# A change to a kernel

A Trainium2 kernel in raw Bass. Each change is traced through the code before it is run; then its result is given, and at the end why.

## The inputs

From the reference program:

~~~python
D_MODEL = 2048
BATCH = 1
SEQ = 256
DEPTH = 1
CHUNK = 64
HEAD_DIM = 128
SWA_Q_HEADS = 8
SWA_KV_HEADS = 2
WINDOW = 128
WINDOW_CHUNKS = WINDOW // CHUNK
SB_HEADS = 8
SB_BLOCK = 128
DN_HEADS = 8
DN_CONV = 4
SWA_Q_W = SWA_Q_HEADS * HEAD_DIM
SWA_KV_W = SWA_KV_HEADS * HEAD_DIM
SB_W = SB_HEADS * HEAD_DIM
DN_W = DN_HEADS * HEAD_DIM
IN_WIDTHS = (SWA_Q_W, SWA_KV_W, SWA_KV_W,
             SB_W, SB_W, SB_W,
             3 * DN_W, DN_HEADS, DN_HEADS, DN_W,
             D_MODEL, D_MODEL, D_MODEL)
N_IN = sum(IN_WIDTHS)
N_GROUPS = 4
EXPERTS_PER_GROUP = 8
N_EXPERTS = N_GROUPS * EXPERTS_PER_GROUP
TOP_K = 2
D_EXPERT = 512
MOE_BLOCK = 128
PLE_DIM = 256
kernel_name = "hybrid_swa_stickbreak_gdn_hiermoe"
~~~

The reference program's inputs, by name, type and shape:

~~~text
x: float32 [1, 256, 2048]
p: float32 [1, 1, 256, 256]
mix_norm: float32 [1, 2048]
w_in: float32 [1, 2048, 14864]
swa_q_norm: float32 [1, 128]
swa_k_norm: float32 [1, 128]
swa_sinks: float32 [1, 8]
sb_q_norm: float32 [1, 128]
sb_k_norm: float32 [1, 128]
dn_conv: float32 [1, 4, 3072]
dn_a_log: float32 [1, 8]
dn_dt_bias: float32 [1, 8]
dn_out_norm: float32 [1, 128]
w_branch_a: float32 [1, 1024, 2048]
w_branch_b: float32 [1, 1024, 2048]
w_branch_c: float32 [1, 1024, 2048]
w_out: float32 [1, 2048, 2048]
ffn_norm: float32 [1, 2048]
w_group: float32 [1, 2048, 4]
b_group: float32 [1, 4]
w_router: float32 [1, 2048, 32]
b_router: float32 [1, 32]
w_e_gate: float32 [1, 32, 2048, 512]
w_e_up: float32 [1, 32, 2048, 512]
w_e_down: float32 [1, 32, 512, 2048]
ple_norm: float32 [1, 2048]
w_ple_gate: float32 [1, 2048, 2048]
w_ple_proj: float32 [1, 256, 2048]
~~~

## The kernel

This version passes the check below. Parts that the changes do not touch are left out, as marked.

~~~python
import concourse.bass as bass
from concourse import mybir
from contextlib import ExitStack
F32 = mybir.dt.float32
F32R = mybir.dt.float32r
I32 = mybir.dt.int32
ALU = mybir.AluOpType
ACT = mybir.ActivationFunctionType
AX = mybir.AxisListType
ds = bass.ds
P = 128
D = 2048
KT = D // P
S = 256
# ... lines 15 to 23 left out
NE, NG, EPG = 32, 4, 8
DE = 512
WIN = 32
NSLOT = 2 * S
# ... lines 28 to 30 left out
BIG = 1e30
F_NGC, F_BETA, F_BEG, F_KD, F_SINK, F_CONV = 0, 2, 4, 6, 8, 9
NF = 21
SMALL = 20
EXP_LN_SET = 6
PAIRS, PRO = 4, 4
NG_U, NU = 72, 88
def gate_units(i):
    return range(4) if i == 0 else range(6 * i - 2, 6 * i + 2)
def branch_units(i):
    return range(6 * i + 8, 6 * i + 10) if i < 11 else range(70, 72)
def out_units(n):
    return range(NG_U + 4 * n, NG_U + 4 * n + 4)
FIRST = 17
TRANSPOSE_AT = (26, 44, 62, 73)
PL_PIECE = (0, 1, 3, 4)
CHUNK_BANK = (0, 1, 2, 3, 4, 5, 0, 1)
ACC_BANK = (6, 4, 2, 0)
CHUNK_ORDER = (0, 1, 4, 5, 2, 3, 6, 7)
def hybrid_trunk(nc, x, p, mix_norm, w_in, swa_q_norm, swa_k_norm, swa_sinks, sb_q_norm, sb_k_norm, dn_conv,
                 dn_a_log, dn_dt_bias, dn_out_norm, w_branch_a, w_branch_b, w_branch_c, w_out, ffn_norm, w_group,
                 b_group, w_router, b_router, w_e_gate, w_e_up, w_e_down, ple_norm, w_ple_gate, w_ple_proj, out):
    ctx = ExitStack()
    with ctx:
        def sb(name, shape, dt=F32):
            return ctx.enter_context(nc.sbuf_tensor(name, shape, dt))
# ... lines 57 to 63 stand in the diff
        base.update(x3T_in=("xnT_in", 8))
        for b in range(PAIRS):
            base[f"ufull{b}"] = (f"full{b}", 16 * (1 + 2 * NH))
        base["u_hi"], base["u_lo"] = ("w_hi", PRO + 8 * NH), ("v_lo", 4 * NH + 1)
        for b in PL_PIECE:
            base[f"plfull{b}"] = (f"mfull{b}", 16 * (NE // 2 if b < 2 else NE))
        def sem(name):
            name = base.get(name, (name, 0))[0]
            if name not in sems:
                sems[name] = ctx.enter_context(nc.semaphore(name))
            return sems[name]
        def event(name, n):
            name, before = base.get(name, (name, 0))
            return sem(name), n + before
        ring_at = -(-nc.sbuf_base // 32) * 32
        ring = sb("ring", [P, 24576])
        x_tok_at = -(-nc.sbuf_base // 32) * 32
        x_tok = sb("x_tok", [P, TT, D])
        xnT_at = -(-nc.sbuf_base // 32) * 32
        xnT = sb("xnT", [P, KT, S])
        mo_at = -(-nc.sbuf_base // 32) * 32
        mo = sb("mo", [P, 10240])
        hp_at = -(-nc.sbuf_base // 32) * 32
        hp = sb("hp", [P, 4096])
        outs = mo[:, 4096:10240].rearrange("p (b h s) -> p b h s", b=3, h=NH)
        Gb = hp[:, 0:2048].rearrange("p (h s) -> p h s", h=NH)
# ... lines 90 to 102 left out
        za, sp = tmp(384), tmp(384)
# ... lines 104 to 111 left out
        abw, abT = r_dn[:, 0:S], r_dn[:, S:2 * S]
# ... lines 113 to 116 left out
        raw_dn = sb("raw_dn", [P, 3, 3 + S])
# ... lines 118 to 130 left out
        ident, ones, nones, negL, upper = (sb(n, [P, P]) for n in ("ident", "ones", "nones", "negL", "upper"))
# ... lines 132 to 135 left out
        iota = sb("iota", [P, NSLOT + WIN])
        ioi = xnT[:, :, :].rearrange("p t s -> p (t s)")[:, 0:NSLOT + WIN].bitcast(I32)
        wr = sb("wr", [P, KT, NG + NE])
        lg = sb("lg", [P, TT, NG + NE])
        desc = sb("desc", [P, NG + NE])
        rt = raw_dn[:, :, :].rearrange("p a b -> p (a b)")[:, 0:768].rearrange("p (i t e) -> p i t e", i=12, t=TT)
        rsm = sb("rsm", [P, 16, TT])
        thr = sb("thr", [NE, 8])
        cntb, nwb = raw_sb[0:NE, 0, 0:P], raw_sb[0:NE, 0, P:S]
        cmp8 = sb("cmp8", [NE, 8])
        posw = sb("posw", [P, 4, NE])
        jobs = sb("jobs", [1, 3, NE], I32)
# ... lines 148 to 150 left out
        lT = raw_sb[0:NG + NE, 1, :]
# ... lines 152 to 155 left out
        swT = tail[:, 768:1024].rearrange("p (t s) -> p t s", t=TT)
        hh, hT, eg = tail[:, 1024:1152], tail[:, 1152:1280], tail[:, 1280:1408]
        ysb = raw_dn[:, :, :].rearrange("p a b -> p (a b)")[:, 0:512]
# ... lines 159 to 180 left out
        m_flat = [ring[:, 4096 * i:4096 * i + 4096].rearrange("p (a n) -> p a n", a=1) for i in range(6)]
        m_flat += [xnT[:, :, :].rearrange("p t s -> p (t s)").rearrange("p (a n) -> p a n", a=1),
                   mo[:, 4096:8192].rearrange("p (a n) -> p a n", a=1)]
        m_gu = [m_flat[i][:, 0, :].rearrange("p (t n) -> p t n", t=8) for i in range(8)]
# ... lines 185 to 190 left out
        bank = [ctx.enter_context(nc.psum_tensor(f"bank{i}", [P, 512], F32)) for i in range(8)]
# ... lines 192 to 201 left out
        weg_v = w_e_gate.rearrange("a e (p t) n -> p (a e) (t n)", p=P)
        weu_v = w_e_up.rearrange("a e (p t) n -> p (a e) (t n)", p=P)
# ... lines 204 to 212 left out
        def _(sp):
            sp.dma_start(x_tok[:], x.rearrange("a (t p) n -> p (a t) n", p=P)).then_inc(sem("x_in"), 16)
            sp.dma_start(ng[:], mix_norm.rearrange("a (t p) -> p (a t)", p=P)).then_inc(sem("ng_in"), 16)
            for s, c in enumerate((SWK, SWK + P)):
                sp.dma_start(slot[s], w_in_v[:, :, c:c + P]).then_inc(sem(f"full{s}"), 16)
# ... lines 218 to 233 left out
            assert len(small) == SMALL
            for s, c in enumerate((SWV, SWV + P)):
                sp.dma_start(slot[2 + s], w_in_v[:, :, c:c + P]).then_inc(sem(f"full{2 + s}"), 16)
            for s in range(8):
                sp.wait_ge(*event("tile_mm", s + 1))
                sp.dma_start(slot[s % PAIRS], w_in_v[:, :, ds(tile_cols(s, 0), P)]).then_inc(sem(f"full{s % PAIRS}"), 16)
            with sp.Fori(1, NH) as h:
                for s in range(8):
                    sp.wait_ge(*event("tile_mm", 8 * h + s + 1))
                    sp.dma_start(slot[s % PAIRS], w_in_v[:, :, ds(tile_cols(s, 1) + (h - 1) * P, P)])\
                        .then_inc(sem(f"full{s % PAIRS}"), 16)
            def unit_load(u):
                if u < PAIRS:
                    sp.wait_ge(*event("tile_mm", 8 * NH + u + 1))
                else:
                    sp.wait_ge(*event("unit_mm", u - PAIRS + 1))
                if u >= NG_U:
                    n, k = (u - NG_U) // 4, 4 * ((u - NG_U) % 4)
                    of = w_out_v[:, k:k + 4, 512 * n:512 * n + 512]
                else:
                    for i in range(12):
                        n, b = i // 3, i % 3
                        if u in gate_units(i):
                            k = 4 * (u - gate_units(i)[0])
                            of = w_in_v[:, k:k + 4, GATE + b * D + 512 * n:GATE + b * D + 512 * n + 512]
                        if u in branch_units(i):
                            k = 4 * (u - branch_units(i)[0])
# ... lines 261 to 266 stand in the diff
                    return sp.dma_start(m_flat[i], weu_v[:, ds(e, 1), (i - 2) * 4096:(i - 2) * 4096 + 4096])
                return sp.dma_start(m_down[i - 4], wed_v[:, ds(e, 1), 2 * (i - 4):2 * (i - 4) + 2, :])
            for u in range(NU):
                unit_load(u)
                if u == 74:
                    for j in range(TT):
                        sp.dma_start(pin[:, j, :], p.rearrange("l a (t p) n -> p (l a t) n", p=P)[:, j, :])\
                            .then_inc(sem("p_in"), 16)
                    sp.wait_ge(*event("unit_mm", gate_units(11)[3] + 1))
                    sp.dma_start(x_tok[:], x.rearrange("a (t p) n -> p (a t) n", p=P)).then_inc(sem("x_in"), 16)
                if u in (78, 80):
                    i = 4 + (u - 78) // 2
                    sp.wait_ge(*event("mT_lo", 8))
                    expert_piece(i, 0).then_inc(sem(f"mfull{i}"), 16)
                if u in (82, 84):
                    i = (u - 82) // 2
                    sp.wait_ge(*event("unit_mm", NG_U))
                    expert_piece(i, 1, 1).then_inc(sem(f"mfull{i + 6}"), 16)
            for i in (0, 2, 1, 3):
                sp.wait_ge(*event("unit_mm", NU - 2 + 2 * (i % 2)))
                expert_piece(i, 0).then_inc(sem(f"mfull{i}"), 16)
            sp.dma_start(wpp, wpp_v).then_inc(sem("wpp_in"), 16)
            sp.wait_ge(*event("jobs", 1))
            def blocks_before(e):
                return sp.value_load(jobs[0:1, 1, ds(e, 1)], min_val=1, max_val=64)
            def later_pieces(h, odd):
                e = 2 * h + odd
                if not (isinstance(h, int) and h == 0):
                    before = blocks_before(e - 1)
                    for i in range(2):
                        sp.wait_ge(*event(f"mused{i}", before))
                        expert_piece(i, e, odd).then_inc(sem(f"mfull{i + 6 * odd}"), 16)
                before = blocks_before(e)
                for i in range(2, 6):
                    sp.wait_ge(*event(f"mused{i}" if i < 5 else "y_mm", before))
                    expert_piece(i, e).then_inc(sem(f"mfull{i}"), 16)
            later_pieces(0, 1)
            with sp.Fori(1, NE // 2) as h:
                for odd in range(2):
                    later_pieces(h, odd)
            before = blocks_before(NE - 1)
            blocks = before + sp.value_load(jobs[0:1, 0, NE - 1:NE], min_val=0, max_val=7) + 1
            for u in range(NPL):
                if u < 4:
                    sp.wait_ge(*event(f"mused{PL_PIECE[u]}", before if u < 2 else blocks))
# ... lines 312 to 322 left out
        def _(pool):
            sel_ = pool.affine_select
            pool.iota(ioi, pattern=[[1, NSLOT + WIN]], base=0, channel_multiplier=0)
            pool.memset(ident[:], 0.0)
            pool.memset(ones[:], 1.0)
# ... lines 328 to 331 left out
            pool.drain()
# ... lines 333 to 336 left out
            sel_(out=upper[:], in_=ones[:], compare_op=ALU.is_gt, fill=0.0, base=0, pattern=[[1, P]], channel_multiplier=-1)
# ... lines 338 to 342 left out
            sel_(out=cumc, in_=ones[:], compare_op=ALU.is_ge, fill=0.0, base=0, pattern=[[1, P]], channel_multiplier=-1)
            sel_(out=sufc, in_=ones[:], compare_op=ALU.is_gt, fill=0.0, base=0, pattern=[[-1, P]], channel_multiplier=1)
            pool.drain()
            pool.memset(masksw[CH:P, 1, CH:P], -BIG)
            pool.drain()
            pool.memset(masksw[0:CH, 0, CH:P], -BIG)
            pool.memset(masksw[0:CH, 2, CH:P], -BIG)
            pool.drain()
            pool.memset(masksw[:, 1, 0:CH], -BIG)
            pool.tensor_scalar(desc[:, 0:NG], iota[:, 0:NG], -1.0, float(NG), ALU.mult, ALU.add)
            pool.tensor_scalar(desc[:, NG:NG + NE], iota[:, 0:NE], -1.0, float(NE), ALU.mult, ALU.add)
            pool.tensor_scalar(thr[:], iota[0:NE, 0:8], float(WIN), float(WIN), ALU.mult, ALU.add)
            pool.drain().then_inc(sem("consts"), 1)
            def lo(p, t):
                pool.wait_ge(*event("w_hi", t + 1))
                pool.tensor_tensor(wl[p][:], slot[p], wh[p][:], ALU.subtract).then_inc(sem("w_lo"), 1)
            lo(0, 0)
            for i in range(8):
                t, k = i // 4, 4 * (i % 4)
                pool.wait_ge(*event("x_hi", i + 1))
                pool.tensor_tensor(xl[:, k:k + 4, t * P:t * P + P], xnT[:, k:k + 4, t * P:t * P + P],
                                   xh[:, k:k + 4, t * P:t * P + P], ALU.subtract).then_inc(sem("x_lo"), 1)
            lo(1, 1)
            pool.wait_ge(*event("small_in", 16 * SMALL))
            pool.tensor_copy(abh[:], abw)
            pool.drain()
            pool.tensor_tensor(abl[:], abw, abh[:], ALU.subtract).then_inc(sem("ab_parts"), 1)
            def lo_pieces(p, t):
                pool.wait_ge(*event("w_hi", t + 1))
                for k in range(0, KT, 4):
                    i = pool.tensor_tensor(wl[p][:, k:k + 4, :], slot[p][:, k:k + 4, :], wh[p][:, k:k + 4, :], ALU.subtract)
                i.then_inc(sem("w_lo"), 1)
            for s in range(1, 8, 2):
                lo_pieces(s % PAIRS, s + PRO)
            with pool.Fori(1, NH) as h:
# ... lines 378 to 383 stand in the diff
            pe.wait_ge(*event("ident", 1))
            def transposes(src, ready, evac, base):
                for i in range(8):
                    t, k = i // 4, 4 * (i % 4)
                    if i % 4 == 0:
                        pe.wait_ge(*event(ready, base // 4 + t + 1))
                    if i >= 4:
                        pe.wait_ge(*event(evac, base + i - 3))
                    for j in range(4):
                        m = pe.transpose(bank[2 + i % 4][:, j * P:j * P + P], src(t, k + j), ident[:])
                    m.then_inc(sem(evac + "_in"), 1)
            transposes(lambda t, k: x_n[:, t, k * P:k * P + P], "x_n", "xnT", 0)
            def tile(to, p, t, lo, part=0, parts=1, hold=None):
                steps = [(w_, x_, k) for w_, x_ in ((wh[p], xh), (wh[p], xl), (wl[p], xh)) for k in range(KT)]
                n = len(steps) // parts
                if part == 0:
                    pe.wait_ge(*event("w_hi", t + 1))
                for i in range(part * n, part * n + n):
                    w_, x_, k = steps[i]
                    if parts == 1 and i == KT:
                        pe.wait_ge(*event("x_lo", 8))
                    if i == 2 * KT:
                        pe.wait_ge(*event(*lo))
                    if hold and i == part * n + n - 1:
                        hold()
                    m = mm(to, w_[:, k, :], x_[:, k, :], start=(i == 0), stop=(i == len(steps) - 1))
# ... lines 410 to 415 left out
            mm(bank[6][:, 0:60], ones[0:1, :], rows[0:1, 0:60], start=True, stop=True).then_inc(sem("rows_bc"), 1)
# ... lines 417 to 420 left out
            m.then_inc(sem("abT"), 1)
            pe.wait_ge(*event("abT_sb", 1))
            pe.wait_ge(*event("rb", 1))
            for t in range(TT):
                m = pe.transpose(bank[6][:, 64 + 16 * t:80 + 16 * t], abT[0:16, t * P:t * P + P], ident[0:16, 0:16])
            m.then_inc(sem("ab_tok"), 1)
# ... lines 427 to 429 left out
            mm(bank[2][:], ones[:], sq_sb, start=True, stop=True).then_inc(sem("ksw_ss"), 1)
# ... lines 431 to 433 left out
            m.then_inc(sem("vT"), 1)
            def dense(h, q, hold=None):
                s = q // 4
                if q % 4 == 0 and not (isinstance(h, int) and 8 * h + s < 2):
# ... lines 438 to 442 left out
            def mix(m, n, dense):
# ... lines 444 to 446 left out
                mm(bank[5][:], ones[:], sq_sb, start=True, stop=True).then_inc(sem("sb_ss"), 1)
# ... lines 448 to 453 left out
                mm(bank[5][:], ones[:], sq_dn, start=True, stop=True).then_inc(sem("dn_ss"), 1)
# ... lines 455 to 457 left out
                mm(bank[5][:, 0:S], ones[:], sq_sw, start=True, stop=True).then_inc(sem("sw_ss"), 1)
# ... lines 459 to 462 left out
                mm(bank[3][:, 0:S], kk[:, 0:P], qk_sb[:, 0:S], start=True, stop=False, skip_group_check=True)
                mm(bank[3][:, S:S + P], kk[:, P:S], qk_sb[:, P:S], start=False, stop=False, skip_group_check=True)\
# ... lines 465 to 481 left out
                kT = kT_sw[:, ds(m // 4, 1), :].rearrange("p a s -> p (a s)")
# ... lines 483 to 486 left out
                mm(bank[3][:, 0:S], negL[:], sp[:, 0:S], start=False, stop=False, skip_group_check=True)
                mm(bank[3][:, P:S], nones[:], sp[:, S:S + P], start=False, stop=False, skip_group_check=True)
                mm(bank[3][:, S:S + P], negL[:], sp[:, S:S + P], start=False, stop=True, skip_group_check=True)\
# ... lines 490 to 500 left out
                for r in range(6):
# ... lines 502 to 518 left out
                    if r == 0:
                        pe.wait_ge(*event("sw_pT", n))
                        pe.wait_ge(*event("sb_v", n))
                        mm(bank[2][:, 0:S], v_sw[:, 0:P], pT[:, 0:S], start=True, stop=False, skip_group_check=True)
                        mm(bank[2][:, P:S], v_sw[:, P:S], pT[:, S:3 * P], start=False, stop=True, skip_group_check=True)\
                            .then_inc(sem("sw_av"), 1)
                    if r == 1:
                        pe.wait_ge(*event("sb_a", n))
                        pe.wait_ge(*event("sw_out", n))
                        mm(bank[2][:, S:2 * S], v_sb[:, 0, :], am[:, 0:S], start=True, stop=False, skip_group_check=True)
                        mm(bank[2][:, S + P:2 * S], v_sb[:, 1, :], am[:, S:3 * P], start=False, stop=True,
                           skip_group_check=True).then_inc(sem("sb_av"), 1)
# ... lines 531 to 566 left out
                mm(bank[5][:, 0:S], ones[:], sq_dn[:, 0:S], start=True, stop=True).then_inc(sem("dn_oss"), 1)
# ... lines 568 to 573 left out
            mm(bank[7][:, 16:32], sufc, gt[:, 4, :], start=True, stop=True).then_inc(sem("gc"), 1)
            for q in range(4, 32):
                dense(0, q)
                if q % 2 == 1 and q // 2 - 2 < 8:
# ... lines 578 to 581 left out
                    mm(bank[4 + i % 2][:], ones[:], (cv if i % 2 == 0 else ex)[:, 0:512], start=True, stop=True)\
                        .then_inc(sem("diag_mm"), 1)
            with pe.Fori(1, NH) as h:
                mix(h - 1, h, lambda q, hold=None: dense(h, q, hold))
            def unit(u, to, hi, lo, k0, first, last, a=0, b=24, hold=None):
# ... lines 587 to 590 left out
                for j in range(a, b):
# ... lines 592 to 598 left out
                    m = mm(to[t][:], x_(k0 + k, t), w_[p][:, k, :], start=(first and j < 8 and k == 0),
# ... lines 600 to 606 left out
            def first_gates(q, hold=None):
# ... lines 608 to 612 left out
                at, end = 96 * (q - q0) // n, 96 * (q - q0 + 1) // n
                while at < end:
                    b = min(end, at // 24 * 24 + 24)
                    gate_unit(i, at // 24, at % 24, b - at // 24 * 24, hold if b == end else None)
                    at = b
# ... lines 618 to 655 left out
            def part_logits(n):
                pe.wait_ge(*event("x1T", 2 * n + 2))
                for k in range(4):
                    m = mm(bank[6][0:NG + NE, 0:S], wr[:, 4 * n + k, :], x1T[n % 2][:, k, :], start=(n + k == 0),
                           stop=(n == 2 and k == 3))
                if n == 2:
                    m.then_inc(sem("lT_mm"), 1)
# ... lines 663 to 666 left out
                if n >= 2:
                    pe.wait_ge(*event("x1", 2 * n - 2))
                for j in range(4):
                    if n == 0:
                        pe.wait_ge(*event("mT_lo", 2 * j + 2))
                    unit(out_units(n)[j], bank[2 * (n % 2):2 * (n % 2) + 2], lambda k, t: mh[:, k, tok(t)],
                         lambda k, t: ml[:, k, tok(t)], 4 * j, j == 0, j == 3)
                    if n == 0 and j == 0:
                        merged_transposes(3)
                    if n and j == 1:
                        x1_transposes(n - 1)
                    if n and j == 2:
                        part_logits(n - 1)
            x1_transposes(3)
            pe.wait_ge(*event("lT", 1))
            for t in range(TT):
                pe.wait_ge(*event("x1T", 7 + t))
                logits = bank[7][:, t * 36:t * 36 + 36]
                mm(logits, lT[:, t * P:t * P + P], ident[0:NG + NE, 0:NG + NE], start=True, stop=False)
                for k in range(4):
                    m = mm(logits, x1T[1][:, k, t * P:t * P + P], wr[:, 12 + k, :], start=False, stop=(k == 3))
            m.then_inc(sem("logits"), 1)
            pe.wait_ge(*event("p_in", 32))
            for j in range(2):
                for t in range(TT):
                    m = pe.transpose(bank[0][:, (2 * j + t) * P:(2 * j + t) * P + P], pin[:, t, j * P:j * P + P], ident[:])
# ... lines 693 to 707 stand in the diff
            def combine(v, t):
                if t == 0:
                    pe.wait_ge(*event("y", v))
                pe.wait_ge(*event("x2", 2 * v - 1 + t))
# ... lines 712 to 718 stand in the diff
                    for j in range(4):
                        m = mm(bank[0][32 * j:32 * j + 32, :], selw[:, t, :], h_rows[:, t, 512 * j:512 * j + 512],
                               start=(t == 0), stop=(t == 1))
                m.then_inc(sem("xg_mm"), 1)
                combine(v, 0).then_inc(sem("c_mm"), 1)
                pe.wait_ge(*event("xg", v))
                for q in range(4):
                    m = pe.transpose(bank[1][:, q * P:q * P + P], xg[:, q * P:q * P + P], ident[:])
# ... lines 727 to 733 stand in the diff
                            m = mm(bank[b][32 * j:32 * j + 32, 0:P], xw[:, 8 * (i % 2) + k, :],
# ... lines 735 to 753 stand in the diff
                pe.transpose(bank[2][:, S:S + P], hh, ident[:]).then_inc(sem("hT_mm"), 1)
                pe.wait_ge(*event("hidT", v))
                for i in range(2):
                    pe.wait_ge(*event(f"mfull{4 + i}", full))
                    for a in range(2):
                        for j in range(4):
                            c = 2 * i + a
                            m = mm(bank[3][32 * j:32 * j + 32, :], hT[:, 32 * c:32 * c + 32],
                                   m_down[i][:, 0, a, j * 512:j * 512 + 512], start=(c == 0), stop=(c == 3))
                    if i == 1:
                        m.then_inc(sem("y_mm"), 1)
                    else:
                        m.then_inc(sem("mused4"), 1)
# ... lines 767 to 776 stand in the diff
                        m = mm(bank[t][:], kT_sw[:, j, t * P:t * P + P], wpp[:, j, ds(n * 512, 512)],
                               start=(j == 0), stop=(j == 1))
                m.then_inc(sem("pple_mm"), 1)
# ... lines 780 to 789 stand in the diff
            more = pe.value_load(jobs[0:1, 0, NE - 1:NE], min_val=0, max_val=7)
            w0 = pe.value_load(jobs[0:1, 1, NE - 1:NE], min_val=0, max_val=64)
            def last_rows(i):
                t, j = i // 4, i % 4
                if i >= 6:
                    pe.wait_ge(*event("x3_lo", i - 5))
                mm(bank[CHUNK_BANK[i]][:], swT[32 * j:32 * j + 32, t, :], ysb[32 * j:32 * j + 32, :], start=True, stop=True)\
                    .then_inc(sem("last_mm"), 1)
            def chunk_T(i):
                t, j = i // 4, i % 4
                pe.wait_ge(*event("x2_last", i + 1))
                for k in range(4):
                    m = pe.transpose(bank[CHUNK_BANK[i]][:, k * P:k * P + P],
                                     x_tok[:, t, (4 * j + k) * P:(4 * j + k) * P + P], ident[:])
                m.then_inc(sem("x3T_in"), 1)
            def ple_mm(u, t, product, ks=range(8), first=False, last=False):
                x_, w_ = ((x3h, plh[u % 2]), (x3l, plh[u % 2]), (x3h, pll[u % 4]))[product]
                for k in ks:
                    m = mm(bank[ACC_BANK[u // 2] + t][:], x_[:, 8 * (u % 2) + k, t * P:t * P + P], w_[:, k, :],
                           start=(first and k == 0), stop=(last and k == 7))
                return m
            pe.wait_ge(*event("y", w0 + more + 2))
            pe.wait_ge(*event("x2", 2 * (w0 + more) + 3))
            for i in range(6):
                last_rows(i)
            for i in range(6):
# ... lines 816 to 818 left out
            for q in range(4):
# ... lines 820 to 824 left out
                for product in range(2):
                    for t in range(TT):
                        pe.wait_ge(*event(("x3_hi", "x3_lo")[product], CHUNK_ORDER.index(4 * t + q) + 1))
                        m = ple_mm(u, t, product, ks, first=(q == 0 and product == 0))
# ... lines 829 to 835 left out
            for u in range(2, NPL - 1):
                pe.wait_ge(*event("p_hi", 2 * u + 2))
                for product in range(3):
                    if product == 2:
                        pe.wait_ge(*event("p_lo", u + 1))
                    for t in range(TT):
                        m = ple_mm(u, t, product, first=(u % 2 == 0 and product == 0), last=(u % 2 == 1 and product == 2))
# ... lines 843 to 855 left out
        def _(act):
# ... lines 857 to 861 left out
            def inverse_root(to, of, scale):
                f(to, of, ACT.Ln, scale=scale, bias=epsb[:, 0:1])
                act.drain()
                return f(to, to, ACT.Exp, scale=-0.5)
            load_exp_ln()
            def mean_squares(ready):
                for t in range(TT):
                    f(dump, x_tok[:, t, :], ACT.Square, accum_out=rs2[:, t:t + 1])
                    act.drain()
# ... lines 871 to 874 left out
            def hi(h, s):
                p, before = s % PAIRS, 0 if isinstance(h, int) and h < 0 else 1 + 2 * h + s // PAIRS
                act.wait_ge(*event(f"full{p}", 16 * (before + 1)))
# ... lines 878 to 886 left out
            act.wait_ge(*event("abT", 1))
            f(abT[0:16, :], bank[7][0:16, 0:S], ACT.Copy).then_inc(sem("abT_sb"), 1)
# ... lines 889 to 891 left out
            act.wait_ge(*event("ksw_ss", 1))
# ... lines 893 to 896 left out
            act.wait_ge(*event("vT", 1))
# ... lines 898 to 902 left out
            act.drain()
            f(gt[:, 1, :], gt[:, 1, :], ACT.Exp, scale=-1.0)
            act.drain()
# ... lines 906 to 910 left out
            def decay_rows(i):
# ... lines 912 to 914 left out
                act.drain().then_inc(sem("Gb"), 1)
# ... lines 916 to 920 left out
            def mix(n, evac, hi, sigmoid_conv):
                act.drain()
# ... lines 923 to 942 left out
                act.drain()
                f(za, za, ACT.Exp, scale=-1.0)
                act.drain()
# ... lines 946 to 948 left out
                f(eG, Gb[:, ds(n - 1, 1), P:S].rearrange("p a s -> p (a s)"), ACT.Exp).then_inc(sem("dn_eg"), 1)
# ... lines 950 to 971 left out
                for r in range(5):
                    act.wait_ge(*event("dn_sqr", 6 * n - 5 + r))
                    f(pm, pm_psum, ACT.Copy).then_inc(sem("dn_roundp"), 1)
                    if r == 0:
                        act.wait_ge(*event("sw_av", n))
                        f(outs[:, 0, ds(n - 1, 1), :].rearrange("p a s -> p (a s)"), bank[2][:, 0:S], ACT.Copy)\
# ... lines 978 to 983 left out
                    if r == 2:
                        evac(3)
                        act.wait_ge(*event("sb_av", n))
                        f(outs[:, 1, ds(n - 1, 1), :].rearrange("p a s -> p (a s)"), bank[2][:, S:2 * S], ACT.Copy)\
# ... lines 988 to 1014 left out
            with act.Fori(1, NH) as h:
# ... lines 1016 to 1030 left out
            def x1_squares(n):
                for t in range(TT):
                    act.wait_ge(*event("x1", 2 * n + t + 1))
                    f(ysb, x_tok[:, t, n * 512:n * 512 + 512], ACT.Square,
                      accum_out=sm[:, 4 * t + n:4 * t + n + 1])
                    act.drain()
# ... lines 1037 to 1053 left out
            act.wait_ge(*event("lT_mm", 1))
            f(lT, bank[6][0:NG + NE, 0:S], ACT.Copy).then_inc(sem("lT"), 1)
# ... lines 1056 to 1058 left out
            act.drain()
            inverse_root(rs2[:, 4:6], rs2[:, 0:2], 1.0 / D).then_inc(sem("x1_rms"), 1)
            act.drain()
# ... lines 1062 to 1068 left out
            act.drain().then_inc(sem("gexps"), 1)
            def window(v):
                act.wait_ge(*event("gate_mm", v))
                f(eg, bank[0][:, 0:P], ACT.Sigmoid).then_inc(sem("gate_sig"), 1)
                act.wait_ge(*event("swT_mm", v))
                f(swT, bank[2][:, 0:S].rearrange("p (t n) -> p t n", t=TT), ACT.Copy).then_inc(sem("swT"), 1)
                act.wait_ge(*event("hT_mm", v))
                f(hT, bank[2][:, S:S + P], ACT.Copy).then_inc(sem("hidT"), 1)
                act.wait_ge(*event("y_mm", v))
                f(ysb, bank[3][:], ACT.Copy).then_inc(sem("y"), 1)
            act.wait_ge(*event("jobs", 1))
            with act.Fori(0, NE) as e:
                more = act.value_load(jobs[0:1, 0, ds(e, 1)], min_val=0, max_val=7)
                w0 = act.value_load(jobs[0:1, 1, ds(e, 1)], min_val=0, max_val=64)
                with act.Fori(0, more + 1) as w:
                    window(w0 + w + 1)
# ... lines 1085 to 1113 left out
            for t in range(TT):
                f(dump3, x_tok[:, t, :], ACT.Square, accum_out=rs2[:, t:t + 1])
                act.drain()
            inverse_root(rs2[:, 4:6], rs2[:, 0:2], 1.0 / D)
            act.drain()
# ... lines 1119 to 1129 left out
        def _(dve):
            tt, ts, stt = dve.tensor_tensor, dve.tensor_scalar, dve.scalar_tensor_tensor
            def nxt():
                dve.drain()
# ... lines 1134 to 1143 left out
            for t in range(TT):
                ts(x_n[:, t, :], x_tok[:, t, :], rs2[:, 4 + t:5 + t], None, ALU.mult).then_inc(sem("x_n"), 1)
            dve.wait_ge(*event("ng_in", 16))
            evac_T(xnT, "xnT", ng)
            def lo(p, t):
                dve.wait_ge(*event("w_hi", t + 1))
                tt(wl[p][:], slot[p], wh[p][:], ALU.subtract).then_inc(sem("v_lo"), 1)
# ... lines 1151 to 1156 left out
            ts(gains[:, 5:6], gains[:, 2:3], HS, None, ALU.mult)
            ts(gains[:, 6:7], gains[:, 0:1], HS, None, ALU.mult)
            dve.wait_ge(*event("rows_bc", 1))
# ... lines 1160 to 1166 left out
            dve.wait_ge(*event("ab_tok", 1))
# ... lines 1168 to 1172 left out
            ts(gt[:, 5, :], gt[:, 5, :], 1.0, None, ALU.add)
# ... lines 1174 to 1176 left out
            dve.wait_ge(*event("gc", 1))
            dve.tensor_copy(gt[:, 6:8, :].rearrange("p i n -> p (i n)"), bank[7][:, 0:32]).then_inc(sem("gc_sb"), 1)
            nxt()
            ts(head[:, F_NGC:F_NGC + 2, :], g_(6), -1.0, None, ALU.mult)
# ... lines 1181 to 1192 left out
            for i in range(8):
# ... lines 1194 to 1198 left out
                if i >= 1:
                    j = i - 1
                    if j % 2 == 0:
                        dve.wait_ge(*event("Gb", j // 2 + 1))
                        dve.engine_nop().then_inc(sem("diag_bc"), 1)
# ... lines 1204 to 1210 left out
            dve.drain().then_inc(sem("head"), 1)
            def tap(j, n):
                if j == 0:
                    dve.wait_ge(*event("raw", 8 * n - 5))
                    dve.tensor_copy(hc[:], head[:, F_CONV:NF, ds(n - 1, 1)].rearrange("p f a -> p (f a)"))
                nxt()
                for part in range(3):
                    o, w = cv[:, part * S:part * S + S], hc[:, 4 * part + j:4 * part + j + 1]
                    if j == 0:
                        ts(o, raw_dn[:, part, 0:S], w, None, ALU.mult)
# ... lines 1221 to 1227 left out
            def mix(n, next_tap, next_silu, lo):
                one = ds(n - 1, 1)
                dve.drain()
                dve.tensor_copy(hs[:], head[:, 0:F_CONV, one].rearrange("p f a -> p (f a)"))
                dve.tensor_copy(v_sw, vt_sw[:, ds((n - 1) // 4, 1), :].rearrange("p a s -> p (a s)"))
# ... lines 1233 to 1252 left out
                tt(spd, spd, bc(upper[:].unsqueeze(1), [P, 2, P]), ALU.mult).then_inc(sem("sb_sp"), 1)
# ... lines 1254 to 1260 left out
                ts(sm[:, 2:4], sm[:, 0:2], hs[:, F_SINK:F_SINK + 1], -1.0, ALU.max, ALU.mult).then_inc(sem("sw_max"), 1)
# ... lines 1262 to 1281 left out
                ts(smx[:, 0:P], smx[:, 0:P], sm[:, 10:11], None, ALU.mult)
                ts(smx[:, P:3 * P], smx[:, P:3 * P], sm[:, 11:12], None, ALU.mult).then_inc(sem("sw_pr"), 1)
# ... lines 1284 to 1325 left out
            with dve.Fori(1, NH) as h:
                mix(h, lambda j: tap(j, h + 1), lambda: silu(h + 1), lambda s: lo(s % PAIRS, 8 * h + s + PRO) if s % 2 == 0 else None)
            def unit_lo(u):
                dve.wait_ge(*event("u_hi", u + 1))
                tt(ul[u % PAIRS], unit_slot[u % PAIRS], uh[u % PAIRS], ALU.subtract).then_inc(sem("u_lo"), 1)
            def o_lo(b):
                dve.wait_ge(*event("o_hi", b + 1))
                tt(ol[:, b, :, :], outs[:, b, :, :], oh[:, b, :, :], ALU.subtract).then_inc(sem("o_lo"), 1)
            mix(NH, lambda j: None, lambda: o_lo(0), lambda s: (unit_lo(s), o_lo(1) if s == 8 else None))
            def prod(i):
# ... lines 1336 to 1343 left out
                for t in range(TT):
                    if b:
                        tt(macc[t], macc[t], esig[t], ALU.add).then_inc(sem("merging"), 1)
                    else:
                        dve.engine_nop().then_inc(sem("merging"), 1)
            def merged_lo(n):
                for t in range(TT):
                    dve.wait_ge(*event("mT_hi", 2 * n + t + 1))
                    tt(ml[:, 4 * n:4 * n + 4, t * P:t * P + P], bank[6 + t][:].rearrange("p (k n) -> p k n", k=4),
                       mh[:, 4 * n:4 * n + 4, t * P:t * P + P], ALU.subtract).then_inc(sem("mT_lo"), 1)
# ... lines 1354 to 1385 left out
            dve.wait_ge(*event("logits", 1))
# ... lines 1387 to 1392 left out
            g4 = rt[:, 0, :, 0:NG]
# ... lines 1394 to 1396 left out
            ts(R(6), R(0), -1.0, None, ALU.mult)
# ... lines 1398 to 1404 left out
            gm = rt[:, 1, :, 0:NG]
            ts(gm, g4, 1.0, BIG, ALU.subtract, ALU.mult)
            nxt()
            el = rt[:, 2]
# ... lines 1409 to 1416 left out
            def first_max(m, first, one_hot, scratch):
                dve.tensor_reduce(R(m), el, AX.X, ALU.max)
                nxt()
                tt(scratch, el, b8(m, NE), ALU.is_equal)
                nxt()
                tt(scratch, scratch, bc(desc[:, NG:].unsqueeze(1), [P, TT, NE]), ALU.mult)
                nxt()
                dve.tensor_reduce(R(first), scratch, AX.X, ALU.max)
                nxt()
                tt(one_hot, bc(desc[:, NG:].unsqueeze(1), [P, TT, NE]), b8(first, NE), ALU.is_equal)
                nxt()
            oh1, oh2 = rt[:, 3], rt[:, 4]
            first_max(2, 3, oh1, rt[:, 5])
            stt(el, oh1, -3e38, el, ALU.mult, ALU.add)
            nxt()
            first_max(4, 5, oh2, rt[:, 5])
            tt(R(7), R(4), R(2), ALU.subtract).then_inc(sem("maxes"), 1)
            O = rt[:, 6]
            tt(O, oh1, oh2, ALU.add).then_inc(sem("chosen"), 1)
            dve.wait_ge(*event("pT_mm", 1))
            dve.tensor_copy(kT_sw[:].rearrange("p j s -> p (j s)"), bank[0][:]).then_inc(sem("pT"), 1)
            dve.wait_ge(*event("counts", 1))
            dve.tensor_copy(cntb, bank[6][0:NE, 128:256])
            nxt()
            tt(cmp8[:], bc(cntb[:, 0:1], [NE, 8]), thr[:], ALU.is_gt)
            nxt()
            dve.tensor_reduce(thr[:, 0:1], cmp8[:], AX.X, ALU.add)
            nxt()
            ts(nwb, bc(thr[:, 0:1], [NE, P]), 1.0, None, ALU.add).then_inc(sem("windows"), 1)
            dve.wait_ge(*event("gexps", 1))
            ts(R(10), R(8), 1.0, None, ALU.add)
            nxt()
            tt(R(10), R(10), R(9), ALU.mult)
            nxt()
            dve.reciprocal(R(11), R(10))
            nxt()
            tt(R(12), R(11), R(8), ALU.mult)
            nxt()
            tt(rt[:, 7], oh1, b8(11, NE), ALU.mult)
# ... lines 1456 to 1474 stand in the diff
                    dve.tensor_copy(pple[:, t, ds(n * 512, 512)], bank[t][:])
            def add(v, t):
                dve.wait_ge(*event("c_mm", 2 * v - 1 + t))
                for j in range(4):
                    o = x_tok[:, t, j * 512:j * 512 + 512]
                    i = tt(o, o, bank[4 + j][:], ALU.add)
                i.then_inc(sem("x2"), 1)
            def window(v, c):
                for t in range(TT):
                    i = ts(selw[:, t, :], iota[:, ds(c, WIN)], pw[:, t:t + 1], None, ALU.is_equal)
                i.then_inc(sem("selw"), 1)
                dve.wait_ge(*event("xg_mm", v))
                dve.tensor_copy(xg, bank[0][:]).then_inc(sem("xg"), 1)
                dve.wait_ge(*event("xw_mm", v))
                tt(xw.rearrange("p (j q) s -> p q j s", j=4), bank[1][:].rearrange("p (q j s) -> p q j s", q=4, j=4),
                   bc(ngf[:].rearrange("p (j q) -> p q j", j=4).unsqueeze(3), [P, 4, 4, WIN]), ALU.mult)\
                    .then_inc(sem("xw"), 1)
                add(v, 0)
                dve.wait_ge(*event("gate_sig", v))
                tt(eg, eg, bank[0][:, 0:P], ALU.mult)
                for t in range(TT):
                    i = ts(sw[:, t, :].rearrange("p (j s) -> p j s", j=4), bc(iota[:, ds(c, WIN)].unsqueeze(1), [P, 4, WIN]),
                           pw[:, t:t + 1], pw[:, 2 + t:3 + t], ALU.is_equal, ALU.mult)
                i.then_inc(sem("sw"), 1)
                nxt()
                dve.wait_ge(*event("up_mm", v))
# ... lines 1501 to 1509 stand in the diff
                    c = nc.s_assert_within(c0 + w * WIN, 0, NSLOT, skip_runtime_bounds_check_because=
                                           "a window starts before its expert's last slot")
                    window(w0 + w + 1, c)
            expert(0)
            projected(0)
            with dve.Fori(1, 4) as e:
                expert(e)
                projected(e)
            with dve.Fori(4, NE) as e:
                expert(e)
            def chunk_add(i):
                t, j = i // 4, i % 4
                o = x_tok[:, t, j * 512:j * 512 + 512]
                dve.wait_ge(*event("last_mm", i + 1))
                tt(o, o, bank[CHUNK_BANK[i]][:], ALU.add).then_inc(sem("x2_last"), 1)
            def chunk_lo(i):
                t, j = i // 4, i % 4
                hi = x3h[:, 4 * j:4 * j + 4, t * P:t * P + P]
                dve.wait_ge(*event("x3_hi", CHUNK_ORDER.index(i) + 1))
                tt(x3l[:, 4 * j:4 * j + 4, t * P:t * P + P], bank[CHUNK_BANK[i]][:].rearrange("p (k n) -> p k n", k=4), hi,
                   ALU.subtract).then_inc(sem("x3_lo"), 1)
            def ple_lo(u):
                for k in range(8):
                    if k % 4 == 0:
                        dve.wait_ge(*event("p_hi", 2 * u + k // 4 + 1))
                    i = stt(pll[u % 4][:, k, :], pl_slot[u % 4][:, k, :], ngp[:, 8 * (u % 2) + k:8 * (u % 2) + k + 1],
                            plh[u % 2][:, k, :], ALU.mult, ALU.subtract)
# ... lines 1537 to 1577 left out
~~~

## The check

Each version is built for the chip and then run in the instruction-level simulator with its race detector on. The run must end, and the outputs must be finite and agree with the reference within bounds. A version can fail by a data race, a semaphore race, a deadlock, NaN or inf, wrong values, a read of memory that it has not written, or a refusal by the build. The simulator fills memory that was never written with NaN and refuses most reads of bytes that still belong to an earlier tile.

## Change 1, to the kernel above

~~~diff
--- before.py
+++ after.py
@@ -57,7 +57,7 @@
         sems = {}
         base = {name: (group, i) for group, names in (
             ("pool_step", ("iota", "ident", "consts")),
-            ("pe_step", ("rows_bc", "abT", "ab_tok", "ksw_ss", "vT", "gc", "lT_mm", "logits", "pT_mm", "counts", "slots")),
+            ("pe_step", ("rows_bc", "abT", "ab_tok", "ksw_ss", "vT", "gc", "lT_mm", "logits", "pT_mm", "counts", "places", "slots")),
             ("act_step", ("x_rms", "abT_sb", "ksw_sq", "ksw_rt", "v_raw", "vt_sw", "ab_sp", "gc_exp", "x1_rms", "gexps")),
             ("dve_step", ("eps", "rb", "kT_sw", "ab_v", "g", "gc_sb", "maxes", "chosen", "pT", "windows",
                           "jobs"))) for i, name in enumerate(names)}
@@ -261,6 +261,10 @@
                             of = w_br_v[b][:, k:k + 4, 512 * n:512 * n + 512]
                 sp.dma_start(unit_slot[u % PAIRS], of).then_inc(sem(f"ufull{u % PAIRS}"), 16)
             def expert_piece(i, e, odd=0):
+                if isinstance(e, int) and e == 0 and i < 2:
+                    return sp.dma_start(m_flat[i], weu_v[:, ds(e, 1), i * 4096:i * 4096 + 4096])
+                if isinstance(e, int) and e == 0 and i < 4:
+                    return sp.dma_start(m_flat[i], weg_v[:, ds(e, 1), (i - 2) * 4096:(i - 2) * 4096 + 4096])
                 if i < 2:
                     return sp.dma_start(m_flat[i + 6 * odd], weg_v[:, ds(e, 1), i * 4096:i * 4096 + 4096])
                 if i < 4:
@@ -378,6 +382,10 @@
                 for s in range(1, 8, 2):
                     lo_pieces(s % PAIRS, 8 * h + s + PRO)
             lo_pieces(1, 8 * NH + 1 + PRO)
+            pool.wait_ge(*event("jobs", 1))
+            pool.memset(swT, 0.0)
+            pool.memset(ysb, 0.0)
+            pool.drain().then_inc(sem("y"), 1)
         @block.tensor
         def _(pe):
             mm = pe.matmul
@@ -693,15 +701,16 @@
             m.then_inc(sem("pT_mm"), 1)
             pe.wait_ge(*event("chosen", 1))
             O = rt[:, 6]
+            mm(bank[6][0:NE, 128:256], O[:, 0, :], ones[:], start=True, stop=False)
+            mm(bank[6][0:NE, 128:256], O[:, 1, :], ones[:], start=False, stop=True).then_inc(sem("counts"), 1)
             mm(bank[7][:, 0:32], upper[:], O[:, 0, :], start=True, stop=False, skip_group_check=True)
             mm(bank[7][:, 32:64], upper[:], O[:, 1, :], start=False, stop=False, skip_group_check=True)
             mm(bank[7][:, 32:64], ones[:], O[:, 0, :], start=False, stop=False, skip_group_check=True)
-            mm(bank[6][0:NE, 128:256], O[:, 0, :], ones[:], start=True, stop=False)
-            mm(bank[6][0:NE, 128:256], O[:, 1, :], ones[:], start=False, stop=True).then_inc(sem("counts"), 1)
             pe.wait_ge(*event("windows", 1))
             for t in range(TT):
-                mm(bank[7][:, t * 32:t * 32 + 32], cntb, upper[0:NE, 0:NE], start=False, stop=(t == 1),
-                   skip_group_check=True)
+                m = mm(bank[7][:, t * 32:t * 32 + 32], cntb, upper[0:NE, 0:NE], start=False, stop=(t == 1),
+                       skip_group_check=True)
+            m.then_inc(sem("places"), 1)
             mm(bank[2][:, 0:32], cntb, upper[0:NE, 0:NE], start=True, stop=True)
             mm(bank[2][:, 32:64], nwb, upper[0:NE, 0:NE], start=True, stop=True)
             mm(bank[2][:, 64:96], nwb, ident[0:NE, 0:NE], start=True, stop=True).then_inc(sem("slots"), 1)
@@ -712,7 +721,8 @@
                 for j in range(4):
                     m = mm(bank[4 + j][:], swT[32 * j:32 * j + 32, t, :], ysb[32 * j:32 * j + 32, :], start=True, stop=True)
                 return m
-            def window(v, gate_full, full, odd):
+            def window(v, gate_full, full, odd, first=False):
+                at = (2, 3, 0, 1) if first else (0, 1, 2, 3)
                 pe.wait_ge(*event("selw", v))
                 pe.wait_ge(*event("hidden", v))
                 for t in range(TT):
@@ -727,7 +737,7 @@
                 m.then_inc(sem("xw_mm"), 1)
                 pe.wait_ge(*event("xw", v))
                 for i, b in ((0, 0), (1, 0), (2, 1), (3, 1)):
-                    piece, n = (i + 6 * odd, gate_full) if i < 2 else (i, full)
+                    piece, n = (at[i] + 6 * odd, gate_full) if i < 2 else (at[i], full)
                     pe.wait_ge(*event(f"mfull{piece}", n))
                     for k in range(8):
                         for j in range(4):
@@ -735,19 +745,19 @@
                                    m_gu[piece][:, k, j * P:j * P + P], start=(i % 2 == 0 and k == 0),
                                    stop=(i % 2 == 1 and k == 7))
                             if i == 2 and k == 0 and j == 0:
-                                m.then_inc(sem("mused1"), 1)
+                                m.then_inc(sem(f"mused{at[1]}"), 1)
                     if i == 1:
                         m.then_inc(sem("gate_mm"), 1)
                         combine(v, 1).then_inc(sem("c_mm"), 1)
                     elif i == 3:
                         m.then_inc(sem("up_mm"), 1)
                     else:
-                        m.then_inc(sem(f"mused{i}"), 1)
+                        m.then_inc(sem(f"mused{at[i]}"), 1)
                 pe.wait_ge(*event("sw", v))
                 for t in range(TT):
                     m = pe.transpose(bank[2][:, t * P:t * P + P], sw[:, t, :], ident[:])
                     if t == 0:
-                        m.then_inc(sem("mused3"), 1)
+                        m.then_inc(sem(f"mused{at[3]}"), 1)
                 m.then_inc(sem("swT_mm"), 1)
                 pe.wait_ge(*event("swT", v))
                 pe.wait_ge(*event("hidden", v + 1))
@@ -767,10 +777,11 @@
             def expert(h, odd):
                 e = 2 * h + odd
                 gate_full, full = (h + 1) * 16, (e + 1) * 16
+                first = isinstance(h, int) and e == 0
+                w0 = 0 if first else pe.value_load(jobs[0:1, 1, ds(e, 1)], min_val=0, max_val=64)
                 more = pe.value_load(jobs[0:1, 0, ds(e, 1)], min_val=0, max_val=7)
-                w0 = pe.value_load(jobs[0:1, 1, ds(e, 1)], min_val=0, max_val=64)
                 with pe.Fori(0, more + 1) as w:
-                    window(w0 + w + 1, gate_full, full, odd)
+                    window(w0 + w + 1, gate_full, full, odd, first)
             def ple_part(n):
                 for t in range(TT):
                     for j in range(2):
@@ -780,10 +791,9 @@
             pe.wait_ge(*event("jobs", 1))
             pe.wait_ge(*event("h_tok", 2))
             pe.wait_ge(*event("wpp_in", 16))
-            with pe.Fori(0, 2) as h:
-                for odd in range(2):
-                    expert(h, odd)
-                    ple_part(2 * h + odd)
+            for e in range(4):
+                expert(e // 2, e % 2)
+                ple_part(e)
             with pe.Fori(2, NE // 2) as h:
                 for odd in range(2):
                     expert(h, odd)
@@ -1456,19 +1466,17 @@
             tt(rt[:, 8], oh2, b8(12, NE), ALU.mult)
             nxt()
             tt(posw[:, 2:4, :], rt[:, 7], rt[:, 8], ALU.add)
-            dve.wait_ge(*event("slots", 1))
+            dve.wait_ge(*event("places", 1))
             pos = bank[7][:, 0:64].rearrange("p (t e) -> p t e", t=TT)
             stt(rt[:, 9], pos, 1.0, O, ALU.add, ALU.mult)
+            nxt()
+            ts(posw[:, 0:2, :], rt[:, 9], 1.0, None, ALU.subtract).then_inc(sem("hidden"), 1)
+            dve.wait_ge(*event("slots", 1))
             dve.tensor_copy(jobs[0:1, 2, :], bank[2][0:1, 0:32])
             dve.tensor_copy(jobs[0:1, 1, :], bank[2][0:1, 32:64])
             ts(jobs[0:1, 0, :], bank[2][0:1, 64:96], 1.0, None, ALU.subtract).then_inc(sem("jobs"), 1)
-            nxt()
-            ts(posw[:, 0:2, :], rt[:, 9], 1.0, None, ALU.subtract)
-            dve.memset(swT, 0.0)
-            dve.memset(ysb, 0.0)
-            dve.drain().then_inc(sem("y"), 1)
-            dve.engine_nop().then_inc(sem("hidden"), 1)
             dve.engine_nop().then_inc(sem("x2"), 1)
+            nxt()
             def projected(n):
                 dve.wait_ge(*event("pple_mm", n + 1))
                 for t in range(TT):
@@ -1501,9 +1509,12 @@
                 tt(hh, eg, bank[1][:, 0:P], ALU.mult).then_inc(sem("hidden"), 1)
                 add(v, 1)
             def expert(e):
+                if not isinstance(e, int):
+                    w0 = dve.value_load(jobs[0:1, 1, ds(e, 1)], min_val=0, max_val=64)
+                    c0 = dve.value_load(jobs[0:1, 2, ds(e, 1)], min_val=0, max_val=NSLOT)
+                else:
+                    w0 = c0 = 0
                 more = dve.value_load(jobs[0:1, 0, ds(e, 1)], min_val=0, max_val=7)
-                w0 = dve.value_load(jobs[0:1, 1, ds(e, 1)], min_val=0, max_val=64)
-                c0 = dve.value_load(jobs[0:1, 2, ds(e, 1)], min_val=0, max_val=NSLOT)
                 dve.tensor_copy(pw[:], posw[:, :, ds(e, 1)].rearrange("p a e -> p (a e)"))
                 nxt()
                 with dve.Fori(0, more + 1) as w:
~~~

### Trace

1. The hunks in order.
   - `pe_step` gains `"places"` before `"slots"`.
   - `expert_piece` for e=0 puts up weights in `m_flat[0..1]` and gate weights in `m_flat[2..3]`.
   - Pool gains a wait on `jobs`, memsets of `swT` and `ysb`, and a drain that increments `y`.
   - PE issues the `counts` matmuls (bank 6) before the bank 7 ones, and the last bank 7 matmul increments `places`.
   - PE `window` takes `first` and permutes pieces and `mused` names through `at`.
   - PE `expert` uses w0=0 for e=0, and the first four experts are unrolled.
   - DVE splits the `slots` wait into `places` and `slots`, moves `posw` and the `hidden` increment earlier, drops both memsets and the drain, and moves `nxt()`.
   - DVE `expert(0)` takes w0=c0=0.

2. Semaphore numbering. With `event` adding the index, `counts` waits for 10, `places` for 11 and `slots` for 12. PE increments in the order pT_mm (9), counts (10), places (11), slots (12). That matches the tuple. Earlier names keep their indices: `logits` is 8 and `lT_mm` 7. The `dve_step` order windows (10), jobs (11) still matches issue order.

3. Do weights and matmuls of expert 0 agree? SP calls `expert_piece(i, 0)` for i = 4, 5, then 0, 2, 1, 3.
   - Piece 0 = up 0:4096, piece 1 = up 4096:8192, piece 2 = gate 0:4096, piece 3 = gate 4096:8192.
   - PE has `at = (2, 3, 0, 1)`. Step i=0 reads piece 2 with `xw` 0..7, and i=1 reads piece 3 with `xw` 8..15, into bank 0. Steps i=2 and i=3 read pieces 0 and 1 into bank 1.
   - `gate_full` = `full` = 16 for e=0, one load on each `mfull`.
   - `expert_piece(i, 1, 1)` and `later_pieces(0, 1)` have e=1, so they stay on the old branch. In the Fori, e is not an int. Shapes are [P,1,4096] on both sides.

4. Are pieces released too early? In a window of expert 0, `mused2` fires on the last matmul of i=0 (piece 2). `mused3` fires on the first matmul of i=2, after i=1 has read piece 3. `mused0` fires at the end of i=2 (piece 0), and `mused1` on the first swT transpose, after i=3 (piece 1). The TensorE page says matmuls complete in program order, so each increment follows the reads it covers.
   - With expert 0 taking b0=2 windows, expert 1's piece 2 waits `mused2` ≥ 2, met only in the second window. Expert 2's piece 0 waits `mused0` ≥ `blocks_before(1)` = 2, also after the last use.
   - Every `mused` still gets one increment per window, so a middle expert and `NE - 1` see the same totals. `mfull0` still ends at 16·16, which the `plfull` base expects.

5. Can SP and PE block each other? Expert 0's six pieces are issued before SP waits on `jobs`. Expert 1's gate halves are in pieces 6 and 7, issued at units 82 and 84. Pieces 2..5 of expert 1 need only expert 0's windows. No cycle arises.

6. Bank 7 and bank 6. On `counts`, DVE reads bank 6 while PE writes bank 7, two different banks. `bank[7][:, 0:32]` start=True clears the bank's bits. Columns 32:64 then overwrite and later add, and after `windows` both column ranges add. Moving the bank 6 group earlier leaves bank 7's bits alone. On `places` DVE reads bank 7 while PE writes bank 2, again apart. The `places` increment sits on the t=1 matmul, the last write of bank 7. The next bank 7 write is `combine`, behind `x2` ≥ 1, whose nop follows the `nxt()` after the `stt`.

7. Pool memset of `ysb` = `raw_dn` 0:512. `rt` has 64 columns per index, so `ysb` covers rt[0..7], including `O` (rt 6) and rt 7. Is anything still reading them?
   - DVE: `tt(posw[:, 2:4, :], rt[:, 7], rt[:, 8])` and the `stt` that reads `O` both precede the `nxt()`, whose drain precedes the instruction that signals `jobs`.
   - The later `ts(posw[:, 0:2, :], rt[:, 9])` reads columns 576:640, outside `ysb`.
   - PE: the reads of `O` precede `slots`, and DVE waits `slots` before signalling `jobs`.
   - ACT: `x1_squares` writes `ysb` before `x1_rms`; its successors lead to `gexps`, which DVE has waited on.
   So the memset follows every printed user.

8. `swT` = `tail` 768:1024. The zeros previously came on DVE after the same chain, and Pool now inherits it through `jobs`. The next accesses are PE `combine(1, 0)`, behind `event("y", 1)`, and ACT's copy behind `swT_mm`, which follows that combine on PE. Could DVE's `selw`, `xg` or `pw` share those bytes, now that DVE no longer precedes itself? Their definitions are left out. From window 2 on `combine(v, 1)` needs `swT` intact, and it comes after those writes, so an overlap would already spoil the passing version's values.

9. Two engines now increment `y`: Pool once, ACT per window. Can `y` ≥ 1 be met by ACT's? ACT's first follows `y_mm`, which PE issues after its own `y` ≥ 1 wait. The final `y` ≥ w0+more+2 equals 1 plus all windows. Pool has no printed work after the memsets, and its drain carries the increment, which covers all its cores. The two memsets touch different tensors and need no wait between them.

10. `hidden` ≥ 1 now comes from the `posw` write, before `jobs`. It guards bank 0 and bank 1 for window 1. The bank 0 reader, the `pT` copy, is far earlier on DVE. PE also waits `jobs` and `selw` before bank 0 is touched. Bank 2's DVE reads end with `jobs`, before PE's transposes into bank 2. `hidden` stays a DVE-only semaphore: 1 here, then one per window, so `hidden` ≥ v+1 keeps its meaning.

11. DVE data dependencies. `rt[:, 9]` then `nxt()` then `posw`; the `jobs` writes and the `posw` write are followed by the moved `nxt()` before `expert(0)` loads `jobs` and copies `posw`. So the removed drain takes no needed ordering with it.

12. Are w0=0 and c0=0 right for expert 0? `upper` is strict (`is_gt`), so column 0 of the prefix sums is zero in both rows. ACT still loads w0 from `jobs` and gets 0, so v agrees across engines. `0 + w * WIN` needs int plus expression, and `1 + 2 * h + s // PAIRS` in `hi` already builds that form.

13. The unrolled PE experts: e=0..3 give h=0,0,1,1, gate_full 16,16,32,32 and full 16,32,48,64. The loop then starts at h=2, full 80. `ple_part(e)` gets n=0..3, matching `projected(0)` and Fori(1, 4). The next window's bank 0 and 1 writes wait `selw`, which follows `projected` on DVE. A few more registers are loaded on PE; how they are allotted is not printed.

14. Weighing. No printed line gives a fault. The riskiest new access is Pool's memset of `ysb` over `rt` 0..7, closed by `pool.wait_ge(*event("jobs", 1))` together with DVE's drain and `slots` wait before it. The remaining doubt lies in hidden aliases and register pressure. The forecast is a pass.

Verdict before the run: it passes the check (chance of passing: 90 in 100).

### Result

The version passed the check. It also gave the right result on a Trainium2 chip.

## Why change 1 passed

A near version failed with a data race:

~~~text
RaceCondition: Single-core race (core 0)
READ(raw_dn) without proper synchronization with prior op WRITE(raw_dn) which is DVE instruction #744, but this READ is only synchronized with DVE instructions through #742.
Prior Instruction I-8125 : DVE TensorScalarPtr wait:S[pe_step]>=11 out=[dt.float32@raw_dn_set+576:[[777, 128], [1, 64]]] in=[dt.float32@bank7_set:[[512, 128], [1, 64]], 1, dt.float32@raw_dn_set+384:[[777, 128], [1, 64]]] op0=AluOpType.add reverse0=False op1=AluOpType.mult reverse1=False apply_transpose=False is_tensor_scalar_addr=False is_scalar_tensor_tensor=True is_tensor_tensor_scan=False negate_second_output=False 
[cut]
~~~

From that version to this one:

~~~diff
--- before.py
+++ after.py
@@ -1470,9 +1470,10 @@
             pos = bank[7][:, 0:64].rearrange("p (t e) -> p t e", t=TT)
             stt(rt[:, 9], pos, 1.0, O, ALU.add, ALU.mult)
+            nxt()
+            ts(posw[:, 0:2, :], rt[:, 9], 1.0, None, ALU.subtract).then_inc(sem("hidden"), 1)
             dve.wait_ge(*event("slots", 1))
             dve.tensor_copy(jobs[0:1, 2, :], bank[2][0:1, 0:32])
             dve.tensor_copy(jobs[0:1, 1, :], bank[2][0:1, 32:64])
             ts(jobs[0:1, 0, :], bank[2][0:1, 64:96], 1.0, None, ALU.subtract).then_inc(sem("jobs"), 1)
-            ts(posw[:, 0:2, :], rt[:, 9], 1.0, None, ALU.subtract).then_inc(sem("hidden"), 1)
             dve.engine_nop().then_inc(sem("x2"), 1)
             nxt()
~~~

The easiest place to break is the `posw` row taken from `rt[:, 9]`. The `stt` writes it straight after `dve.wait_ge(*event("places", 1))`, and `ts(posw[:, 0:2, :], rt[:, 9], ...)` reads it back on the same engine. In this version `nxt()`, whose first line is `dve.drain()`, stands between them.

The near version had no `nxt()` there. Its read came after the `slots` wait, two copies and the `jobs` instruction. Its message names the `stt`: a write to raw_dn+576 (9 × 64) with `wait:S[pe_step]>=11`, which is `places`. That write is DVE #744, while the read was synchronized only through #742. The part of the message shown prints no reader instruction. The `posw` `ts` is the only printed read of `rt[:, 9]`, and the version that passed differs only in that `ts` and the `nxt()` before it. The `slots` wait orders DVE behind PE, and not behind DVE's own write.

The message supplies the deciding rule: a read needs synchronization with the earlier DVE write. The Trainium skill's VectorE page agrees that program order alone is no such fence. It also reports that one intervening DVE op removed the stale read, and the near version had three, so harm on a chip is unclear (near version on a chip: not run).

The kernel before the change had `nxt()` ahead of this `ts`. The same `nxt()` also drains the reads of `rt` 0 to 7 before `jobs` lets Pool clear `ysb`.

The trace in hindsight. Step 11 decided it, with "`rt[:, 9]` then `nxt()` then `posw`"; step 7 used the same drain for the `ysb` memset. The final weighing ranked that memset as riskiest, while the near version failed at `rt[:, 9]`.

Step 2 is false in "Earlier names keep their indices: `logits` is 8 and `lT_mm` 7". The tuple indices are 7 and 6; 8 and 7 are the wait values for n = 1. The values 10, 11 and 12 for `counts`, `places` and `slots` recount correctly.

Step 8 rested on left-out definitions of `selw`, `xg` and `pw`, and step 13 left PE register use open. The pass settles that the build accepts the registers and that the checker saw no race on this run's inputs.

To carry over. When a signal and its producing instruction are moved earlier on VectorE, check that a wait or an explicit drain still separates each same-engine write from its read; a wait on another engine's semaphore does not cover that pair when that engine has not waited for the write, directly or through another engine.
